# A change to a kernel

A Trainium2 kernel in Tile. Each change is traced through the code before it is run; then its result is given, and at the end why.

## The inputs

From the reference program:

~~~python
D_MODEL = 1024
BATCH = 1
SEQ = 4096
DEPTH = 1
DEC_BATCH = 8
DEC_SEQ = 1
PAST_LEN = 4096
PAGE_SIZE = 128
A_HEADS = 4
A_DK = 128
A_DV = 128
A_WIDTH = A_HEADS * A_DV
A_QKV = 3 * A_WIDTH
CONV_W = 4
CHUNK = 64
B_HEADS = 8
B_KV_HEADS = 2
B_HD = 64
B_GROUP = B_HEADS // B_KV_HEADS
B_WIDTH = B_HEADS * B_HD
B_KV_WIDTH = B_KV_HEADS * B_HD
WINDOW = 128
BLOCK = 128
ROPE_THETA = 10000.0
MIX_WIDTH = A_WIDTH + B_WIDTH
DEEPNORM_ALPHA = (2 * DEPTH) ** 0.25
DEEPNORM_BETA = (8 * DEPTH) ** -0.25
LN_EPS = 1e-5
RMS_EPS = 1e-6
L2_EPS = 1e-6
OFF_A_QKV = 0
OFF_A_Z = OFF_A_QKV + A_QKV
OFF_A_BETA = OFF_A_Z + A_WIDTH
OFF_A_DECAY = OFF_A_BETA + A_HEADS
OFF_B_Q = OFF_A_DECAY + A_HEADS
OFF_B_K = OFF_B_Q + B_WIDTH
OFF_B_V = OFF_B_K + B_KV_WIDTH
OFF_B_Z = OFF_B_V + B_KV_WIDTH
PROJ_COLS = OFF_B_Z + B_WIDTH
kernel_name = "hymba_gdn_swa_sink_decode_step"
~~~

The reference program's inputs, by name, type and shape:

~~~text
x_prompt: float32 [1, 4096, 1024]
x_sample: float32 [8, 1, 1024]
state_conv: float32 [1, 8, 3, 1536]
state_delta: float32 [1, 8, 4, 128, 128]
cache_swa_k: float32 [1, 8, 128, 2, 64]
cache_swa_v: float32 [1, 8, 128, 2, 64]
c_prompt: float32 [1, 1024]
c_sample: float32 [8, 1024]
w_ada: float32 [1, 1024, 3072]
b_ada: float32 [1, 3072]
w_in: float32 [1, 1024, 3336]
conv_w: float32 [1, 4, 1536]
a_log: float32 [1, 4]
dt_bias: float32 [1, 4]
norm_a: float32 [1, 128]
sinks: float32 [1, 8]
w_out: float32 [1, 1024, 1024]
ln_g: float32 [1, 1024]
ln_b: float32 [1, 1024]
~~~

## The kernel

This version passes the check below. Parts that the changes do not touch are left out, as marked.

~~~python
import numpy as np
import concourse.bass as bass
import concourse.tile as tile
import concourse.bacc as bacc
from concourse import mybir
from concourse.bass_utils import run_bass_kernel_spmd
from contextlib import ExitStack
F32 = mybir.dt.float32
F16 = mybir.dt.float16
BF16 = mybir.dt.bfloat16
AF = mybir.ActivationFunctionType
ALU = mybir.AluOpType
PSUM = bass.MemoryType.PSUM
DRAM = bass.MemoryType.DRAM
D = 1024
NB = 8
OFF_AZ = 1536
OFF_BD = 2048
OFF_BQ = 2056
OFF_BK = 2568
OFF_BZ = 2824
WS = 64.0
IWS = 1.0 / WS
ALPHA = 2.0 ** 0.25
# ... lines 25 to 27 left out
OUTS = ["y_prompt", "y_sample", "conv_p", "delta_p", "swa_k_p", "swa_v_p",
        "conv_s", "delta_s", "swa_k_s", "swa_v_s"]
def body(ctx, tc, I, O, seq):
    nc = tc.nc
    NS = seq // 256
    NT = seq // 128
    pe, act, dve, pool, sp = nc.tensor, nc.scalar, nc.vector, nc.gpsimd, nc.sync
    def mm(out, l, r, st=True, sp_=True):
        pe.matmul(out, l, r, start=st, stop=sp_)
    cst = ctx.enter_context(tc.tile_pool(name="cst", bufs=1))
    dr = ctx.enter_context(tc.tile_pool(name="dr", bufs=1, space=DRAM))
    cf = cst.tile([128, 704], F32, name="cf")
    act.dma_start(cf, I["cf"])
    ident = cf[:, 0:128]
    ones = cf[:, 256:384]
    lv0 = cf[:, 384:640]
    c16 = cst.tile([128, 256], F16, name="c16")
    pool.dma_start(c16, I["c16"])
    id16 = c16[:, 0:128]
    triU = c16[:, 128:256]
    cb = cst.tile([128, 256], BF16, name="cb")
    dve.tensor_copy(cb[:, 0:128], ident)
    dve.tensor_copy(cb[:, 128:256], cf[:, 128:256])
    idb = cb[:, 0:128]
    negm = cb[:, 128:256]
    half_neg = cf[:, 640:672]
    half_pos = cf[:, 672:704]
    smc = cst.tile([128, 20], F32, name="smc")
    pool.dma_start(smc[:, 0:4], I["a_log"][0:1, :].to_broadcast([128, 4]))
    pool.dma_start(smc[:, 4:8], I["dt_bias"][0:1, :].to_broadcast([128, 4]))
    pool.dma_start(smc[:, 8:16], I["sinks"][0:1, :].to_broadcast([128, 8]))
    nega = cst.tile([128, 4], F32, name="nega")
    act.activation(nega, smc[:, 0:4], AF.Exp)
# ... lines 61 to 63 left out
    shiftT = cst.tile([128, 8, 9], F32, name="shiftT")
    scaleT = cst.tile([128, 8, 9], F32, name="scaleT")
    gateT = cst.tile([128, 8, 9], F32, name="gateT")
    cols = cst.tile([128, 128], F32, name="cols")
    cw64 = cst.tile([128, 12], F32, name="cw64")
    hsT = cst.tile([128, 8, 16], F16, name="hsT")
    fS = cst.tile([128, NT, 4], F32, name="fS")
    msT = cst.tile([128, 8, 8], F32, name="msT")
    def cwj(j, blk):
        return cols[:, 24 + 12 * j + blk:25 + 12 * j + blk]
    normc = cols[:, 72:73]
    hD = dr.tile([NS, 128, 4096], F16, name="hD")
    oD = dr.tile([NT, 128, 512], F32, name="oD")
    wD = dr.tile([6, 2, 128, 1024], F16, name="wD")
    wS = dr.tile([2, 8, 128, 3584], F16, name="wS")
    bD = dr.tile([NT, 128, 512], F32, name="bD")
    D1 = [dr.tile([32, 1024], F32, name=f"D1_{i}") for i in range(2)]
    D2 = [dr.tile([32, 1024], F32, name=f"D2_{i}") for i in range(2)]
    wv = I["w_in"][0].rearrange("(k p) c -> p k c", p=128)
    av = I["w_ada"][0].rearrange("(k p) c -> p k c", p=128)
    def softplus_ops(t, x, out, shape, nm):
        ab = t.tile(shape, F32, name=nm + "ab", bufs=2)
        dve.scalar_tensor_tensor(ab, x, -1.0, x, op0=ALU.mult, op1=ALU.max)
        u = t.tile(shape, F32, name=nm + "u", bufs=2)
        act.activation(u, ab, AF.Exp, scale=-1.0)
        p = t.tile(shape, F32, name=nm + "p", bufs=2)
        dve.tensor_scalar(p, u, LOG1P[-1], None, op0=ALU.mult)
        for c in LOG1P[-2::-1]:
            dve.scalar_tensor_tensor(p, p, c, u, op0=ALU.add, op1=ALU.mult)
        dve.scalar_tensor_tensor(out, x, 0.0, p, op0=ALU.max, op1=ALU.add)
    hpx = ctx.enter_context(ExitStack())
    hp = hpx.enter_context(tc.tile_pool(name="hp", bufs=2))
    with ExitStack() as p1:
        w1a = p1.enter_context(tc.tile_pool(name="w1a", bufs=1))
        w1b = p1.enter_context(tc.tile_pool(name="w1b", bufs=1))
        wf = p1.enter_context(tc.tile_pool(name="wf", bufs=2))
        w1p = p1.enter_context(tc.tile_pool(name="w1p", bufs=1))
        stg = p1.enter_context(tc.tile_pool(name="stg", bufs=2))
        wk = p1.enter_context(tc.tile_pool(name="wk", bufs=2))
        sml = p1.enter_context(tc.tile_pool(name="sml", bufs=2))
        pga = p1.enter_context(tc.tile_pool(name="pga", bufs=1, space=PSUM))
        pxt = p1.enter_context(tc.tile_pool(name="pxt", bufs=1, space=PSUM))
        pst = p1.enter_context(tc.tile_pool(name="pst", bufs=1, space=PSUM))
        pj = p1.enter_context(tc.tile_pool(name="pj", bufs=2, space=PSUM))
        pgi = p1.enter_context(tc.tile_pool(name="pgi", bufs=3, space=PSUM))
        def tr_ps(shape, dt=F32):
            return pst.tile(shape, dt, name="tr")
        def xt_ps(shape, dt=F32):
            return pxt.tile(shape, dt, name="xt")
        def load_x(s):
            xs = []
            for a in range(2):
                x = wf.tile([128, D], F32, name="x", bufs=2)
                sp.dma_start(x, I["x_prompt"][0, s * 256 + a * 128:s * 256 + (a + 1) * 128, :])
                xs.append(x)
            return xs
        def xt_tr(xs, pools, kps=range(4)):
            out = []
            for kp, p in zip(kps, pools):
                ps = p.tile([128, 2, 256], F32, name={id(pxt): "xt", id(pj): "pj"}.get(id(p), "tr"))
                for kk in range(2):
                    k = 2 * kp + kk
                    for a in range(2):
                        pe.transpose(ps[:, kk, a * 128:(a + 1) * 128], xs[a][:, k * 128:(k + 1) * 128], ident)
                out.append(ps)
            return out
        nbig = [0]
        def big():
            nbig[0] += 1
            return wk.tile([128, 1024], F32, name=("Aqk", "Kd", "Vn")[nbig[0] % 3], bufs=2)
        def ada(i):
            st = big()
            sp.dma_start(st, I["w_ada"][0, i // 2 * 128:i // 2 * 128 + 128, i % 2 * 1024:i % 2 * 1024 + 1024])
            return st
        adas = [ada(i) for i in range(6)]
        rows = wf.tile([128, 128], F32, name="dec", bufs=2)
# ... lines 140 to 143 left out
        crow = wf.tile([9, D], F32, name="th", bufs=1)
        act.dma_start(crow[0:1, :], I["c_prompt"])
        act.dma_start(crow[1:9, :], I["c_sample"])
        xs_rows = wk.tile([8, D], F32, name="U", bufs=1)
        sp.dma_start(xs_rows, I["x_sample"].rearrange("b o d -> (b o) d"))
        xs = load_x(0)
        ps = tr_ps([128, 8, 9])
        for k in range(8):
            pe.transpose(ps[:, k, :], crow[:, k * 128:(k + 1) * 128], ident[0:9, 0:9])
        cT = w1p.tile([128, 8, 9], F32, name="cT")
        dve.tensor_copy(cT, ps)
        cT16 = w1p.tile([128, 2, 8, 9], F16, name="cT16")
        dve.tensor_copy(cT16[:, 0], cT)
        dve.tensor_sub(cT16[:, 1], cT, cT16[:, 0])
        ps = tr_ps([128, 128])
        pe.transpose(ps, rows, ident)
        dve.tensor_copy(cols, ps)
        dve.tensor_scalar(cw64, cols[:, 60:72], IWS, None, op0=ALU.mult)
        def gate_cols():
            part, dst, one = 2, gateT, 1.0
            for blk in range(8):
                cc = part * 8 + blk
                ps = xt_ps([128, 9])
                for hf in range(2):
                    st = stg.tile([128, 4, 256], F32, name="stg")[:, 0:2].rearrange("p a (b c) -> p (a b) c", c=128)
                    sp.dma_start(st, av[:, 4 * hf:4 * hf + 4, cc * 128:(cc + 1) * 128])
                    for k in range(4):
                        mm(ps, st[:, k, :], cT[:, 4 * hf + k, :], hf + k == 0, hf + k == 4)
                dve.tensor_scalar(dst[:, blk, :], ps, cols[:, cc:cc + 1], one, op0=ALU.add, op1=ALU.add)
                yield
        def split(dst_h, dst_l, src):
            act.activation(dst_h, src, AF.Copy, scale=WS)
            dve.scalar_tensor_tensor(dst_l, src, WS, dst_h, op0=ALU.mult, op1=ALU.subtract)
        rps = [pgi.tile([9, 512], F32, name="pgi") for _ in range(3)] + [pga.tile([9, 512], F32, name="pga")]
        xp = xt_tr(xs, (pj, pj, pxt, pst))
        for k in range(8):
            w16 = wk.tile([128, 2, 2, 1024], F16, name="kqv", bufs=2)
            for z in range(2):
                st = adas[2 * k + z] if 2 * k + z < 6 else ada(2 * k + z)
                split(w16[:, z, 0], w16[:, z, 1], st)
                for ci, wi in ((0, 0), (1, 0), (0, 1)):
                    for q in range(2):
                        mm(rps[2 * z + q], cT16[:, ci, k, :], w16[:, z, wi, q * 512:(q + 1) * 512],
                           k == 0 and ci + wi == 0, k == 7 and wi == 1)
        arow = wk.tile([9, 2048], F32, name="kqv", bufs=2)
        for q in range(4):
            if q % 2 == 0:
                act.activation(arow[:, q * 512:(q + 1) * 512], rps[q], AF.Copy, scale=IWS)
            else:
                dve.tensor_scalar(arow[:, q * 512:(q + 1) * 512], rps[q], IWS, None, op0=ALU.mult)
        ps = pgi.tile([128, 16, 9], F32, name="pgi")
        for b in range(16):
            pe.transpose(ps[:, b, :], arow[:, b * 128:(b + 1) * 128], ident[0:9, 0:9])
# ... lines 197 to 199 left out
        ps = pgi.tile([128, 8, 8], F32, name="pgi")
        for k in range(8):
            pe.transpose(ps[:, k, :], xs_rows[:, k * 128:(k + 1) * 128], ident[0:8, 0:8])
        hs32 = wk.tile([128, 8, 8], F32, name="ut", bufs=1)
        dve.tensor_mul(hs32, ps, scaleT[:, :, 1:9])
# ... lines 205 to 208 left out
        def load_w1(g):
            t = (w1a if g < 8 else w1b).tile([128, 2, 8, 128], F16, name=f"w1_{g}")
            st = big().rearrange("p (k c) -> p k c", k=8)
            sp.dma_start(st, wv[:, :, g * 128:(g + 1) * 128])
            split(t[:, 0], t[:, 1], st)
            w1[g] = t
        wbd = w1p.tile([128, 8, 16], F16, name="wbd")
        wbd32 = wk.tile([128, 8, 8], F32, name="r", bufs=1)
        def load_bd():
            sp.dma_start(wbd32, wv[:, :, OFF_BD:OFF_BD + 8])
            split(wbd[:, :, 0:8], wbd[:, :, 8:16], wbd32)
        hist = w1p.tile([128, 12, 3], F32, name="hist")
        dve.memset(hist, 0.0)
        S = w1p.tile([128, 4, 128], F32, name="S")
        dve.memset(S, 0.0)
        VTd = [w1p.tile([128, 8, 128], F32, name=f"VTd{i}") for i in range(1)]
        XE = [w1p.tile([128, 2, 4, 128], F16, name=f"XE{i}") for i in range(1)]
        XZ = [w1p.tile([128, 2, 4, 128], F16, name=f"XZ{i}") for i in range(1)]
        V64 = [w1p.tile([128, 2, 4, 64], F16, name=f"V64{i}") for i in range(1)]
        VR = [w1p.tile([128, 2, 4, 64], F16, name=f"VR{i}") for i in range(1)]
        for t in VTd + XE + XZ + V64 + VR:
            pool.memset(t, 0.0)
        def xt(s, xs, pre=()):
            hT = hp.tile([128, 2, 8, 256], F16, name="hT", bufs=2)
            for kp in range(4):
                ps = pre[kp] if kp < len(pre) else xt_tr(xs, (pxt,), (kp,))[0]
                h32 = wf.tile([128, 2, 256], F32, name="h32", bufs=2)
                for kk in range(2):
                    k = 2 * kp + kk
                    if pre and kk == 1:
                        dve.tensor_scalar(h32[:, kk], ps[:, kk], scaleT[:, k, 0:1], shiftT[:, k, 0:1],
                                          op0=ALU.mult, op1=ALU.add)
# ... lines 241 to 247 left out
        def front(s, hT, ahead):
# ... lines 249 to 254 left out
            bdS = sml.tile([128, 2, 16], F32, name="bdS")
            act.activation(bdS, bd, AF.Copy, scale=IWS)
            x8 = sml.tile([128, 2, 8], F32, name="x8")
            dve.tensor_add(x8, bdS[:, :, 0:8], bdS[:, :, 8:16])
            be = sml.tile([128, 2, 4], F32, name="be")
            act.activation(be, x8[:, :, 0:4], AF.Tanh, scale=0.5)
            dve.tensor_scalar(be, be, 1.0, 0.5, op0=ALU.add, op1=ALU.mult)
            xd = sml.tile([128, 2, 4], F32, name="xd")
            dve.tensor_add(xd, x8[:, :, 4:8], dtb[:, None, :].to_broadcast([128, 2, 4]))
            g = sml.tile([128, 2, 4], F32, name="g")
# ... lines 265 to 267 left out
            g16 = sml.tile([128, 2, 8], F16, name="g16")
# ... lines 269 to 274 left out
            G = sml.tile([128, 4, 8], F32, name="G")
# ... lines 276 to 278 left out
            eGl = sml.tile([128, 2, 4], F32, name="eGl")
            decs = []
            for c in range(2):
                dec = wf.tile([128, 4, 128], F32, name="dec", bufs=2)
                pg = pga.tile([128, 4, 128], F32, name="pga")
# ... lines 284 to 293 left out
            kqv = wk.tile([128, 8, 256], F32, name="kqv", bufs=2)
            vv = wf.tile([128, 4, 256], F32, name="vv", bufs=1)
            U = wk.tile([128, 8, 128], F32, name="U", bufs=1)
            U16 = wk.tile([128, 2, 8, 128], F16, name="U16", bufs=1)
            Aqk = wk.tile([128, 8, 128], F32, name="Aqk", bufs=2)
            Kd = wk.tile([128, 8, 128], F32, name="Kd", bufs=2)
            Vn = wk.tile([128, 8, 128], F32, name="Vn", bufs=2)
            sse = sml.tile([128, 2, 8], F32, name="sse")
            sc = sml.tile([128, 6, 8], F32, name="sc")
            junk = wf.tile([128, 128], F32, name="junk", bufs=1)
            def group(grp, dst):
                for pr in range(2):
                    b0 = grp * 4 + pr * 2
                    u = wf.tile([128, 2, 259], F32, name="u", bufs=3)
                    pool.tensor_copy(u[:, :, 0:3], hist[:, b0:b0 + 2, :])
                    ps = pj.tile([128, 2, 256], F32, name="pj")
                    for b2 in range(2):
                        n = 0
                        w = w1[b0 + b2]
                        for k in range(8):
                            for wi, hi in ((0, 0), (0, 1), (1, 0)):
                                mm(ps[:, b2, :], w[:, wi, k, :], hT[:, hi, k, :], n == 0, n == 23)
                                n += 1
                    act.activation(u[:, :, 3:259], ps, AF.Copy, scale=IWS)
                    for b2 in range(2):
# ... lines 319 to 321 left out
                        for j in range(3):
                            dve.scalar_tensor_tensor(d, u[:, b2, j:j + 256], cwj(j, blk), d,
                                                     op0=ALU.mult, op1=ALU.add)
                    pool.tensor_copy(hist[:, b0:b0 + 2, :], u[:, :, 256:259])
                th = wf.tile([128, 4, 256], F32, name="th", bufs=1)
                act.activation(th, dst, AF.Tanh, scale=0.5)
                dve.scalar_tensor_tensor(dst, th, 1.0, dst, op0=ALU.add, op1=ALU.mult)
            group(1, kqv[:, 4:8])
            for c in range(2):
                pk = tr_ps([128, 4, 128])
                for h in range(4):
                    pe.transpose(pk[:, h, :], kqv[:, 4 + h, c * 128:(c + 1) * 128], ident)
                for h in range(4):
                    m = 4 * c + h
# ... lines 336 to 338 left out
            dve.tensor_scalar(sc[:, 5], sse[:, 1], 0.25, None, op0=ALU.mult)
            pool.tensor_tensor(sc[:, 0], sc[:, 5], half_pos[:, 0:8], op=ALU.pow)
            dve.reciprocal(sc[:, 1], sse[:, 1])
            dve.tensor_mul(sc[:, 2], be.rearrange("p a b -> p (a b)"), sc[:, 1])
# ... lines 343 to 345 left out
            for c in range(2):
                cs = slice(c * 128, (c + 1) * 128)
                for hp in range(2):
                    pa = pga.tile([128, 2, 2, 128], F32, name="pga")
# ... lines 350 to 378 left out
        def lanes(s, U):
# ... lines 380 to 384 left out
            LU = w1p.tile([128, 32, 32], F32, name="LU", bufs=1)
            for cg in range(4):
                sp.dma_start(LU[32 * cg:32 * cg + 32].rearrange("p a b -> p (a b)"), d1)
            LV = w1p.tile([128, 8, 32], F32, name="LV", bufs=1)
            dve.tensor_copy(LV.rearrange("p a b -> p (a b)"), lv0)
            lt = w1p.tile([128, 8, 32], F32, name="lt", bufs=1)
# ... lines 391 to 404 left out
            vt16 = w1p.tile([128, 2, 8, 2, 32], F16, name="vt16")
# ... lines 406 to 410 left out
        def gdn_inv(c, U16, vt, vt16):
            V = wk.tile([128, 4, 128], F32, name="V", bufs=2)
            Vo = wk.tile([128, 2, 4, 2, 32], F16, name="Vo", bufs=1)
            xe, xz, v64, vr = XE[0], XZ[0], V64[0], VR[0]
            m0 = 4 * c
            def mm3(out, l, r):
                for n, (a, b) in enumerate(P3):
                    mm(out, l(a), r(b), n == 0, n == 2)
            def sub(dst, src):
                act.activation(dst[0], src, AF.Copy)
                dve.tensor_sub(dst[1], src, dst[0])
            pb = pgi.tile([128, 4, 128], F32, name="pgi")
# ... lines 423 to 427 left out
            px = pgi.tile([128, 4, 2, 32], F32, name="pgi")
# ... lines 429 to 431 left out
            pv = pgi.tile([128, 4, 2, 32], F32, name="pgi")
# ... lines 433 to 437 left out
            pt = pgi.tile([128, 4, 128], F32, name="pgi")
# ... lines 439 to 441 left out
            p2 = pgi.tile([128, 4, 64], F32, name="pgi")
# ... lines 443 to 445 left out
            p3 = pgi.tile([128, 4, 64], F32, name="pgi")
# ... lines 447 to 450 left out
        def gdn_c(s, c, kqv, G, sc, Aqk, Kd, Vn, eGl, V):
            cs = slice(c * 128, (c + 1) * 128)
            m0 = 4 * c
            pk = pgi.tile([128, 4, 128], F32, name="pgi")
            for h in range(4):
                mm(pk[:, h, :], kqv[:, 4 + h, cs], S[:, h, :])
            r = wk.tile([128, 4, 128], F32, name="r", bufs=1)
# ... lines 458 to 460 left out
            pq = pgi.tile([128, 4, 128], F32, name="pgi")
            for h in range(4):
                mm(pq[:, h, :], kqv[:, h, cs], S[:, h, :])
            oq = wk.tile([128, 4, 128], F32, name="oq", bufs=2)
            for h in range(4):
                act.activation(oq[:, h, :], pq[:, h, :], AF.Copy, scale=G[:, 0, m0 + h:m0 + h + 1])
            pw = pgi.tile([128, 4, 128], F32, name="pgi")
            for h in range(4):
                mm(pw[:, h, :], V[:, h, :], r[:, h, :])
            ut = wk.tile([128, 4, 128], F32, name="ut", bufs=1)
            dve.tensor_mul(ut, pw, sc[:, 2, m0:m0 + 4][:, :, None].to_broadcast([128, 4, 128]))
            pS = pgi.tile([128, 4, 128], F32, name="pgi")
# ... lines 473 to 477 left out
            po = pgi.tile([128, 4, 128], F32, name="pgi")
# ... lines 479 to 482 left out
            ss = sml.tile([128, 4], F32, name="ss")
# ... lines 484 to 488 left out
        def prep(i):
            i, hf = divmod(i, 2)
            st = stg.tile([128, 4, 256], F32, name="stg")[:, 0:2].rearrange("p a (b c) -> p (a b) c", c=128)
            sp.dma_start(st, wv[:, 4 * hf:4 * hf + 4, OFF_BQ + 128 * i:OFF_BQ + 128 * i + 128])
            t = stg.tile([128, 4, 2, 256], F16, name="wt", bufs=1)
            t2 = t[:, 0:2].rearrange("p a b (c d) -> p a (b c) d", d=128)
            split(t2[:, 0], t2[:, 1], st)
            sp.dma_start(wD[i, hf], t2.rearrange("p a k c -> p (a k c)"))
        def prep_s(i):
            blk, r = divmod(i, 8)
            u, kp = divmod(r, 2)
            b = stg.tile([128, 4, 256], F32, name="stg")
# ... lines 501 to 519 left out
            t = stg.tile([128, 3, 256], F32, name="stt", bufs=1)
            def split_s(w, src):
                act.activation(w[:, :, 0], src, AF.Copy)
                pool.tensor_tensor(w[:, :, 1], src, w[:, :, 0], op=ALU.subtract)
            def diff(o, x, y):
                pool.tensor_tensor(o, x, y, op=ALU.subtract)
# ... lines 526 to 529 left out
            w = stg.tile([128, 4, 2, 256], F16, name="wt", bufs=1)
            split_s(w, b)
            sp.dma_start(wS[blk, r][:, 0:2048], w.rearrange("p a b c -> p (a b c)"))
            w = stg.tile([128, 4, 2, 256], F16, name="wt", bufs=1)
            split_s(w[:, 0:3], t)
            sp.dma_start(wS[blk, r][:, 2048:3584], w[:, 0:3].rearrange("p a b c -> p (a b c)"))
        def dec_a():
# ... lines 537 to 544 left out
            ul = dt_.tile([128, 12, 8], F32, name="ul", bufs=1)
            us = dt_.tile([128, 12, 8], F32, name="us", bufs=1)
# ... lines 547 to 553 left out
            bds = dt_.tile([8, 16], F32, name="bds", bufs=1)
            act.activation(bds, bd, AF.Copy, scale=IWS)
            bdx = dt_.tile([8, 8, 8], F32, name="bdx", bufs=1)
            b8 = dt_.tile([8, 8], F32, name="b8", bufs=1)
# ... lines 558 to 561 left out
            be = dt_.tile([128, 4, 8], F32, name="dbe", bufs=1)
            act.activation(be, rp[:, 0:4, :], AF.Tanh, scale=0.5)
            dve.tensor_scalar(be, be, 1.0, 0.5, op0=ALU.add, op1=ALU.mult)
            xd = dt_.tile([128, 4, 8], F32, name="dxd", bufs=1)
            dve.tensor_add(xd, rp[:, 4:8, :], dtb[:, :, None].to_broadcast([128, 4, 8]))
            g = dt_.tile([128, 4, 8], F32, name="dg", bufs=1)
            softplus_ops(sml, xd, g, [128, 4, 8], "dsp")
            dve.tensor_mul(g, g, nega[:, :, None].to_broadcast([128, 4, 8]))
            eg = dt_.tile([128, 4, 8], F32, name="deg", bufs=1)
            act.activation(eg, g, AF.Exp)
            yield
            crs = [wf.tile([24, 1024], F32, name="x", bufs=2) for _ in range(2)]
# ... lines 574 to 580 left out
            cbuf = dt_.tile([128, 12, 8, 3], F32, name="cbuf", bufs=1)
            act.activation(cbuf.rearrange("p a b j -> p a (b j)"), cps, AF.Copy)
            y = dt_.tile([128, 12, 8], F32, name="dy", bufs=1)
            y2 = dt_.tile([128, 12, 8], F32, name="dy2", bufs=1)
# ... lines 585 to 592 left out
            cns = [wf.tile([8, 1024], F32, name="x", bufs=2) for _ in range(2)]
# ... lines 594 to 601 left out
            sqp = dt_.tile([128, 12, 8], F32, name="dsq", bufs=1)
# ... lines 603 to 605 left out
            rn = dt_.tile([64, 2], F32, name="drn", bufs=1)
# ... lines 607 to 610 left out
            kq = dt_.tile([128, 4, 8, 2], F32, name="dkq", bufs=1)
# ... lines 612 to 614 left out
            prod = dt_.tile([128, 4, 8], F32, name="dprod", bufs=1)
# ... lines 616 to 618 left out
            qk = dt_.tile([128, 4, 8], F32, name="dqk", bufs=1)
            dve.tensor_copy(qk, qkp)
            oT = dt_.tile([128, 4, 8], F32, name="doT", bufs=1)
            yield
            for b in range(8):
                Sb = wk.tile([128, 4, 128], F32, name="Sb", bufs=1)
# ... lines 625 to 628 left out
                t1 = sml.tile([128, 4], F32, name="dt1")
                dl = sml.tile([128, 4], F32, name="ddl")
# ... lines 631 to 646 left out
            osq = dt_.tile([128, 4, 8], F32, name="dosq", bufs=1)
# ... lines 648 to 650 left out
            of = dt_.tile([32, 2], F32, name="dof", bufs=1)
# ... lines 652 to 664 left out
        def ahead(s):
            if s < NS:
                nxt[0] = xt(s, load_x(s))
# ... lines 668 to 687 left out
        hr = w1p.tile([36, 128], F32, name="hr")
# ... lines 689 to 691 left out
    with ExitStack() as p2:
        wzp = p2.enter_context(tc.tile_pool(name="wzp", bufs=1, side="right", **W2))
        wz = wzp.tile([128, 8, 7, 2, 2, 128], F16, name="wz")
        lnp = p2.enter_context(tc.tile_pool(name="lnp", bufs=1, side="right", **W2))
        gateB = lnp.tile([128, D], F32, name="gateB")
        lng = lnp.tile([128, D], F32, name="lng")
        lnb = lnp.tile([128, D], F32, name="lnb")
        zt = lnp.tile([128, 8, 8], F32, name="ezt")
        p2a = p2.enter_context(ExitStack())
        w2a = p2a.enter_context(tc.tile_pool(name="w2a", bufs=1, **W2))
        wa = p2a.enter_context(tc.tile_pool(name="wa", bufs=2, **W2))
        wk = p2a.enter_context(tc.tile_pool(name="wk2", bufs=2, **W2))
        sml = p2a.enter_context(tc.tile_pool(name="sml2", bufs=2, **W2))
        pst = p2.enter_context(tc.tile_pool(name="pst2", bufs=2, side="right", space=PSUM, **W2))
        pso = p2a.enter_context(tc.tile_pool(name="pso", bufs=1, side="right", space=PSUM, **W2))
        pss = p2a.enter_context(tc.tile_pool(name="pss", bufs=2, side="right", space=PSUM, **W2))
        pjx = p2a.enter_context(ExitStack())
        ptq = pjx.enter_context(tc.tile_pool(name="ptq", bufs=1, space=PSUM, **W2))
        pj = pjx.enter_context(tc.tile_pool(name="pj2", bufs=2, space=PSUM, **W2))
        def tr_ps(shape, dt=F32):
            return pst.tile(shape, dt, name="tr")
        def load2(s):
            hT = hp.tile([128, 2, 8, 256], F16, name="hT", bufs=2)
            sp.dma_start(hT.rearrange("p a k t -> p (a k t)"), hD[s])
            return hT
        hTs = [load2(0)]
        wkv, wq = [w2a.tile([128, n, 2, 2, 4, 128], F16, name=nm) for n, nm in ((2, "wkv"), (4, "wq"))]
        for w, u0, n in ((wkv, 4, 2), (wq, 0, 4)):
            sp.dma_start(w.rearrange("p u f a k c -> p u f (a k c)"), wD[u0:u0 + n].rearrange("u f p x -> p u f x"))
        swam = w2a.tile([128, 256], F32, name="swam")
        sp.dma_start(swam, I["swam"])
        def rope(dst, src, cs, n, nh, t):
            cb_ = cs[0:n, None, None, 0:32].to_broadcast([n, nh, 2, 32])
            sb_ = cs[0:n, None, 32:64].to_broadcast([n, nh, 32])
            dve.tensor_mul(dst, src, cb_)
            dve.tensor_mul(t[:, :, 0, :], src[:, :, 1, :], sb_)
            dve.tensor_mul(t[:, :, 1, :], src[:, :, 0, :], sb_)
            dve.tensor_sub(dst[:, :, 0, :], dst[:, :, 0, :], t[:, :, 0, :])
            dve.tensor_add(dst[:, :, 1, :], dst[:, :, 1, :], t[:, :, 1, :])
        kv16 = {}
        def tile2(i, hT):
            a = i % 2
            ts = slice(a * 128, (a + 1) * 128)
            cs = sml.tile([128, 64], F32, name="cs")
            sp.dma_start(cs, I["rope"][i * 128:(i + 1) * 128, :])
            def prj(dst, w):
                n = 0
                for k in range(8):
                    for hi, wi in ((0, 0), (0, 1), (1, 0)):
                        mm(dst.rearrange("p (u c) -> p u c", c=128), hT[:, hi, k, ts], w[:, :, k // 4, wi, k % 4, :],
                           n == 0, n == 23)
                        n += 1
            pkv = pj.tile([128, 2, 2, 64], F32, name="pj")
            prj(pkv.rearrange("p a b c -> p (a b c)"), wkv)
            pq = pj.tile([128, 8, 2, 32], F32, name="pj")
            prj(pq.rearrange("p a b c -> p (a b c)"), wq)
            kr = wa.tile([128, 2, 2, 32], F32, name="kr", bufs=1)
            kt = wa.tile([128, 2, 2, 32], F32, name="kt", bufs=1)
            rope(kr, pkv[:, 0].rearrange("p a (b c) -> p a b c", b=2), cs, 128, 2, kt)
            v = wa.tile([128, 2, 64], F32, name="v", bufs=1)
            act.activation(v, pkv[:, 1], AF.Copy, scale=IWS)
            v16 = wa.tile([128, 2, 2, 64], F16, name="v16", bufs=4)
# ... lines 754 to 756 left out
            ks = wa.tile([128, 2, 2, 2, 64], F16, name="ks", bufs=1)
# ... lines 758 to 763 left out
            pkt = ptq.tile([128, 4, 128], F16, name="tq")
            for z in range(4):
                pe.transpose(pkt[:, z, :], ks[:, z // 2, z % 2].rearrange("p a b -> p (a b)"), id16)
            kT = wa.tile([128, 2, 2, 128], F16, name="kT", bufs=3)
            act.activation(kT.rearrange("p a b c -> p (a b) c"), pkt, AF.Copy)
            qr = wa.tile([128, 8, 2, 32], F32, name="qr", bufs=1)
            qt = wa.tile([128, 8, 2, 32], F32, name="qt", bufs=1)
            rope(qr, pq, cs, 128, 8, qt)
            qs = wa.tile([128, 8, 2, 64], F16, name="qs", bufs=1)
# ... lines 773 to 775 left out
            pqt = ptq.tile([128, 8, 128], F16, name="tq")
            for h in range(8):
                pe.transpose(pqt[:, h, :], qs[:, h].rearrange("p a b -> p (a b)"), id16)
            qT = wa.tile([128, 8, 128], F16, name="qT", bufs=2)
# ... lines 780 to 784 left out
            Sm = wk.tile([128, 8, 256], F32, name="Sm", bufs=1)
            mx = sml.tile([128, 8], F32, name="mx")
            for hq in range(4):
                pS = pss.tile([128, 2, 256], F32, name="pS")
# ... lines 789 to 801 left out
            nm = sml.tile([128, 8], F32, name="nm")
            dve.tensor_scalar(nm, mx, -1.0, None, op0=ALU.mult)
            sm_ = sml.tile([128, 8], F32, name="sm")
# ... lines 805 to 807 left out
            es = sml.tile([128, 8], F32, name="es")
# ... lines 809 to 811 left out
            ri = sml.tile([128, 8], F32, name="ri")
            dve.reciprocal(ri, sm_)
            yield
            po = pso.tile([128, 8, 64], F32, name="po")
            for h in range(8):
                kv = h // 4
                if h % 2 == 0:
# ... lines 819 to 822 left out
                    PT = wk.tile([128, 2, 2, 2, 128], F16, name="PT", bufs=2)
# ... lines 824 to 833 left out
            ob = wk.tile([128, 4, 2, 64], F32, name="ob", bufs=2)
# ... lines 835 to 837 left out
        def chan(dst, wts):
            n = len(wts)
            for j, (wh, wl, k) in enumerate(wts):
                mm(dst, wh, hsT[:, k, :], j == 0, False)
            for j, (wh, wl, k) in enumerate(wts):
                mm(dst[:, 0:8], wl, hsT[:, k, 0:8], False, j == n - 1)
        def dec_b1(T):
# ... lines 845 to 850 left out
            tl = T.tile([128, 6, 8], F32, name="etl")
            pr = T.tile([128, 6, 8], F32, name="epr")
            act.activation(tl, ps[:, :, 8:16], AF.Copy, scale=IWS)
            dve.scalar_tensor_tensor(pr, ps[:, :, 0:8], IWS, tl, op0=ALU.mult, op1=ALU.add)
            rs_ = T.tile([8, 6, 128], F32, name="ers")
# ... lines 856 to 860 left out
            cs = T.tile([8, 64], F32, name="ecs")
            sp.dma_start(cs, I["rope"][seq:seq + 1, :].to_broadcast([8, 64]))
            qr = wa.tile([8, 8, 2, 32], F32, name="qr", bufs=1)
            kr = T.tile([8, 2, 2, 32], F32, name="ekr")
            t_ = wa.tile([8, 8, 2, 32], F32, name="qt", bufs=1)
            rope(qr, rs_[:, 0:4].rearrange("p a (b c d) -> p (a b) c d", b=2, c=2), cs, 8, 8, t_)
            rope(kr, rs_[:, 4].rearrange("p (b c d) -> p b c d", b=2, c=2), cs, 8, 2, t_[:, 0:2])
            vr = T.tile([8, 128], F32, name="evr")
# ... lines 869 to 871 left out
            qv = T.tile([8, 4, 2, 64], F32, name="eqv")
# ... lines 873 to 876 left out
            Qz = T.tile([128, 576], F32, name="eQz")
# ... lines 878 to 884 left out
            kn = T.tile([128, 8], F32, name="ekn")
            dve.tensor_copy(kn, pk_)
            yield
            ps_s = pso.tile([64, 129], F32, name="po")
            Vc = T.tile([128, 8, 128], F32, name="eVc")
            for b in range(8):
                kc = T.tile([128, 128], F32, name="ekc", bufs=2)
# ... lines 892 to 895 left out
                kT = T.tile([128, 129], F32, name="ekT", bufs=2)
# ... lines 897 to 899 left out
            sk = T.tile([64, 1], F32, name="esk")
            for b in range(8):
                sp.dma_start(sk[8 * b:8 * b + 8, :], I["sinks"].rearrange("o h -> h o"))
            P = T.tile([64, 129], F32, name="eP")
            dve.tensor_scalar(P, ps_s, 0.125, None, op0=ALU.mult)
            mx = T.tile([64, 4], F32, name="emx")
# ... lines 906 to 917 left out
            PT = T.tile([128, 2, 64], F32, name="ePT")
            dve.tensor_copy(PT, ppt)
            pov = pso.tile([128, 64], F32, name="po")
            for b in range(8):
                mm(pov[:, 8 * b:8 * b + 8], Vc[:, b, :], PT[:, 0, 8 * b:8 * b + 8])
            ob = T.tile([128, 8, 8], F32, name="eob")
# ... lines 924 to 930 left out
        def start2(i):
            if i < NT:
                if i % 2 == 0 and i > 0:
                    hTs[0] = load2(i // 2)
                tiles[i] = tile2(i, hTs[0])
                next(tiles[i])
        def loadS(w, blk):
            sp.dma_start(w.rearrange("p r q a k c -> p r (q a k c)"), wS[blk].rearrange("r p x -> p r x"))
        B11, T3, B21, B22, T1, T2, T4 = range(7)
        def tmp():
            return s2.tile([128, 4, 128], F32, name="t", bufs=4)
        def ztmp():
            return zp.tile([128, 4, 128], F32, name="zt3", bufs=3)
        def split3(src, pool_):
            q = pool_.tile([128, 2, 4, 128], F16, name="S", bufs=4)
            act.activation(q[:, 0], src, AF.Copy)
            dve.tensor_sub(q[:, 1], src, q[:, 0])
            return q
        def padd(o, x, y, sgn):
            pool.tensor_tensor(o, x, y, op=ALU.add if sgn > 0 else ALU.subtract)
        def block(W, A11, A12, A22, S, done, last=False):
            def prod(A, q):
                dst = ppp.tile([128, 512], F32, name="pp")
                n = 0
                for k in range(4):
                    for hi, wi in ((0, 0), (0, 1), (1, 0)):
                        mm(dst.rearrange("p (u c) -> p u c", c=128), A[:, hi, k, :], W[:, k // 2::2, q, wi, k % 2, :],
                           n == 0, n == 11)
                        n += 1
                return dst
            def ut():
                return zp.tile([128, 512], F32, name="u", bufs=4)
# ... lines 963 to 993 left out
        def layer_norm(r, n, last, eps=1e-5):
            st = sml.tile([128, 2, 6], F32, name="bst")
            mv = sml.tile([128, 2], F32, name="bmv")
# ... lines 997 to 999 left out
            rs = sml.tile([128, 2], F32, name="rs")
# ... lines 1001 to 1009 left out
        def z_sums(s):
            hT = zp.tile([128, 2, 8, 256], F16, name="hT2", bufs=1)
            sp.dma_start(hT.rearrange("p a k t -> p (a k t)"), hD[s])
            def A(t, k, hl):
                return hT[:, hl, 4 * k:4 * k + 4, 128 * t:128 * t + 128]
# ... lines 1015 to 1033 left out
        def z_block(s):
            z = zq[s] = {}
            def done(t, ch, src):
                zs = z[t, ch] = zp.tile([128, 512], F32, name="zs", bufs=4)
                act.activation(zs, src, AF.Silu, scale=IWS)
            block(wz, *hq.pop(s), done)
        def load_o(s):
            o = []
            for t in range(2):
                oa = zp.tile([128, 512], F32, name="oa", bufs=2)
                sp.dma_start(oa, oD[2 * s + t])
                ob = zp.tile([128, 4, 2, 64], F32, name="ob", bufs=2)
                sp.dma_start(ob.rearrange("p j a d -> p (j a d)"), bD[2 * s + t])
                o.append((oa, ob))
            oq_[s] = o
        def mixes(s):
            z = zq.pop(s)
            m = []
            for t, (oa, ob) in enumerate(oq_.pop(s)):
                for h in range(4):
                    hs = slice(h * 128, (h + 1) * 128)
                    dve.scalar_tensor_tensor(oa[:, hs], oa[:, hs], fS[:, 2 * s + t, h:h + 1], z[t, 0][:, hs],
                                             op0=ALU.mult, op1=ALU.mult)
                dve.tensor_mul(ob, ob, z[t, 1].rearrange("p (a j d) -> p j a d", a=2, j=4))
                m.append((oa, ob.rearrange("p j a d -> p (j a d)")))
            return m
        def mix_quads(m, last=False):
            f, A = {}, {}
            sp_ = zp if last else s2
            if last:
                spare = zp.tile([128, 2, 8, 256], F16, name="hT2", bufs=1).rearrange("p a k t -> p (a k t)")
            for t, c in ((1, 0), (1, 1), (0, 0), (0, 1)):
# ... lines 1066 to 1070 left out
                if (t, c) != (1, 0):
                    if last:
                        q = spare[:, 1024 * len(A):1024 * len(A) + 1024].rearrange("p (a k t) -> p a k t", a=2, k=4)
                    else:
                        q = s2.tile([128, 2, 4, 128], F16, name="A", bufs=3)
# ... lines 1076 to 1087 left out
        def out_block(s, Q):
            x = {}
            last = s == NS - 1
            for t in (0, 1):
                for c in range(2):
                    x[t, c] = (zp.tile([128, 512], F32, name="zs", bufs=4) if last else
                               s2.tile([128, 512], F32, name="x3", bufs=4))
# ... lines 1095 to 1097 left out
            def done(t, ch, C):
                (dve if last else pool).tensor_tensor(C, C, gateB[:, 512 * ch:512 * ch + 512], op=ALU.mult)
                dve.scalar_tensor_tensor(x[t, ch], x[t, ch], ALPHA, C, op0=ALU.mult, op1=ALU.add)
                got.append((t, ch))
                if (t, 1 - ch) in got:
                    layer_norm((x[t, 0], x[t, 1]), 128, last and t == 0)
                    for c in range(2):
                        sp.dma_start(O["y_prompt"][0, s * 256 + 128 * t:s * 256 + 128 * t + 128,
                                                   512 * c:512 * c + 512], x[t, c])
            block(wo, *Q, done, last)
        def dec_b2():
            def q4(W, b, qs_, rows, cols):
                return [(W[:, 2 * b + k // 2, q, 0, k % 2, cols], W[:, 2 * b + k // 2, q, 1, k % 2, cols], 4 * r + k)
                        for q, r in zip(qs_, rows) for k in range(4)]
# ... lines 1112 to 1120 left out
            tl = sml.tile([128, 8, 8], F32, name="etl2", bufs=1)
            pr = sml.tile([128, 8, 8], F32, name="epr2", bufs=1)
# ... lines 1123 to 1126 left out
            m16 = sml.tile([128, 8, 16], F16, name="em16", bufs=1)
# ... lines 1128 to 1142 left out
            for q in range(2):
                qsl = slice(q * 512, (q + 1) * 512)
                xr = s2.tile([8, 512], F32, name="x3", bufs=4)
                sp.dma_start(xr, I["x_sample"].rearrange("b o d -> (b o) d")[:, qsl])
                p_ = tr_ps([8, 4, 128])
                for b in range(4):
                    pe.transpose(p_[:, b, :], tl[:, 4 * q + b, :], ident)
                dve.scalar_tensor_tensor(xr, xr, ALPHA, p_.rearrange("p a b -> p (a b)"), op0=ALU.mult, op1=ALU.add)
                r.append(xr)
# ... lines 1152 to 1159 left out
        dec = dec_b1(decp.enter_context(tc.tile_pool(name="decp", bufs=1, side="right", **W2)))
        for i in range(NT):
            next(tiles[i])
            start2(i + 2)
            next(tiles.pop(i), None)
            if i >= 2 and dec is not None:
                if next(dec, 0) == 0:
                    dec = None
                    decp.close()
            if i == 2:
# ... lines 1170 to 1172 left out
                for q in range(2):
                    gp = tr_ps([128, 4, 128])
                    for b in range(4):
                        mm(gp[:, b, :], gateT[:, 4 * q + b, 0:1].to_broadcast([128, 128]), ident)
                    act.activation(gateB[:, q * 512:(q + 1) * 512], gp.rearrange("p a b -> p (a b)"), AF.Copy,
                                   scale=IWS)
            if i == max(NT - 4, 2):
# ... lines 1180 to 1183 left out
                zp = p2.enter_context(tc.tile_pool(name="zp", bufs=1, side="right", **W2))
# ... lines 1185 to 1187 left out
        with ExitStack() as px:
            ppp = px.enter_context(tc.tile_pool(name="ppz", bufs=3, space=PSUM, **W2))
# ... lines 1190 to 1192 left out
        wop = p2.enter_context(tc.tile_pool(name="wop", bufs=1, **W2))
        wo = wop.tile([128, 8, 7, 2, 2, 128], F16, name="wo")
        loadS(wo, 1)
        s2 = p2.enter_context(tc.tile_pool(name="s2", bufs=1, **W2))
        sml = p2.enter_context(tc.tile_pool(name="sml3", bufs=2, **W2))
        ppp = p2.enter_context(tc.tile_pool(name="ppp", bufs=6, space=PSUM, **W2))
# ... lines 1199 to 1203 left out
        Q = mix_quads(m)
        for s in range(NS):
# ... lines 1206 to 1216 left out
            Q = Qn
            if s >= min(1, NS - 1):
                next(dec, None)
        for _ in dec:
            pass
def host_consts(seq):
    cf = np.zeros((128, 704), np.float32)
    i = np.arange(128)
    cf[:, 0:128] = np.eye(128)
    cf[:, 128:256] = np.where(i[:, None] > i[None, :], -1e30, 0.0)
    cf[:, 256:384] = 1.0
    lane = np.zeros((128, 8, 32), np.float32)
    for p in range(128):
        for jj in range(8):
            lane[p, jj, 4 * jj + p // 32] = 1.0
    cf[:, 384:640] = lane.reshape(128, 256)
    cf[:, 640:672] = -0.5
    cf[:, 672:704] = 0.5
    swam = np.zeros((128, 256), np.float32)
    swam[:, 0:128] = np.where(i[None, :] >= i[:, None], 0.0, -1e30)
    swam[:, 128:256] = np.where(i[None, :] <= i[:, None], 0.0, -1e30)
    c16 = np.zeros((128, 256), np.float16)
    c16[:, 0:128] = np.eye(128)
    c16[:, 128:256] = i[:, None] <= i[None, :]
    half = 32
    inv = np.float32(1.0) / (10000.0 ** (np.arange(half) / half)).astype(np.float32)
    pos = np.concatenate([np.arange(seq), [4096]]).astype(np.float32)
    ang = (pos[:, None] * inv[None, :].astype(np.float32)).astype(np.float32)
    rope = np.concatenate([np.cos(ang), np.sin(ang)], 1).astype(np.float32) * np.float32(IWS)
    return {"cf": cf, "c16": c16, "rope": rope, "swam": swam}
def kernel(**inputs):
    arrays = {k: np.ascontiguousarray(v) for k, v in inputs.items()}
    seq = arrays["x_prompt"].shape[1]
    shapes = {"y_prompt": arrays["x_prompt"].shape, "y_sample": arrays["x_sample"].shape,
# ... lines 1251 to 1256 left out
    I, feed = {}, {}
    for k, v in arrays.items():
        feed[f"in_{k}_dram"] = v
        I[k] = nc.dram_tensor(f"in_{k}_dram", v.shape, mybir.dt.from_np(v.dtype), kind="ExternalInput").ap()
    O = {k: nc.dram_tensor(f"out_{k}_dram", shapes[k], F32, kind="ExternalOutput").ap() for k in OUTS}
# ... lines 1262 to 1267 left out
~~~

## The check

Each version is built for the chip and then run in the instruction-level simulator with its race detector on. The run must end, and the outputs must be finite and agree with the reference within bounds. A version can fail by a data race, a semaphore race, a deadlock, NaN or inf, wrong values, a read of memory that it has not written, or a refusal by the build. The simulator fills memory that was never written with NaN and refuses most reads of bytes that still belong to an earlier tile. Tile gives a tile its slot at its first write; tiles of one tag take their slots in the order in which the code first writes them, while other ready work may be reordered; a deadlock over slots is found when the kernel is built.

## Change 1, to the kernel above

~~~diff
--- before.py
+++ after.py
@@ -36,8 +36,9 @@
         pe.matmul(out, l, r, start=st, stop=sp_)
     cst = ctx.enter_context(tc.tile_pool(name="cst", bufs=1))
     dr = ctx.enter_context(tc.tile_pool(name="dr", bufs=1, space=DRAM))
-    cf = cst.tile([128, 704], F32, name="cf")
-    act.dma_start(cf, I["cf"])
+    cf = cst.tile([128, 713], F32, name="cf")
+    act.dma_start(cf[:, 0:128], I["cf"][:, 0:128])
+    pool.dma_start(cf[:, 128:], I["cf"][:, 128:])
     ident = cf[:, 0:128]
     ones = cf[:, 256:384]
     lv0 = cf[:, 384:640]
@@ -136,14 +137,14 @@
             sp.dma_start(st, I["w_ada"][0, i // 2 * 128:i // 2 * 128 + 128, i % 2 * 1024:i % 2 * 1024 + 1024])
             return st
         adas = [ada(i) for i in range(6)]
+        crow = wf.tile([9, D], F32, name="th", bufs=1)
+        act.dma_start(crow[0:1, :], I["c_prompt"])
+        act.dma_start(crow[1:9, :], I["c_sample"])
         rows = wf.tile([128, 128], F32, name="dec", bufs=2)
         dve.memset(rows, 0.0)
         act.dma_start(rows[0:24, :], I["b_ada"][0].rearrange("(a b) -> a b", b=128))
         act.dma_start(rows[24:72, :], I["conv_w"][0].rearrange("j (a b) -> (j a) b", b=128))
         act.dma_start(rows[72:73, :], I["norm_a"])
-        crow = wf.tile([9, D], F32, name="th", bufs=1)
-        act.dma_start(crow[0:1, :], I["c_prompt"])
-        act.dma_start(crow[1:9, :], I["c_sample"])
         xs_rows = wk.tile([8, D], F32, name="U", bufs=1)
         sp.dma_start(xs_rows, I["x_sample"].rearrange("b o d -> (b o) d"))
         xs = load_x(0)
@@ -152,9 +153,9 @@
             pe.transpose(ps[:, k, :], crow[:, k * 128:(k + 1) * 128], ident[0:9, 0:9])
         cT = w1p.tile([128, 8, 9], F32, name="cT")
         dve.tensor_copy(cT, ps)
-        cT16 = w1p.tile([128, 2, 8, 9], F16, name="cT16")
-        dve.tensor_copy(cT16[:, 0], cT)
-        dve.tensor_sub(cT16[:, 1], cT, cT16[:, 0])
+        cT16 = w1p.tile([128, 8, 18], F16, name="cT16")
+        dve.tensor_copy(cT16[:, :, 0:9], cT)
+        dve.tensor_sub(cT16[:, :, 9:18], cT, cT16[:, :, 0:9])
         ps = tr_ps([128, 128])
         pe.transpose(ps, rows, ident)
         dve.tensor_copy(cols, ps)
@@ -174,18 +175,18 @@
         def split(dst_h, dst_l, src):
             act.activation(dst_h, src, AF.Copy, scale=WS)
             dve.scalar_tensor_tensor(dst_l, src, WS, dst_h, op0=ALU.mult, op1=ALU.subtract)
-        rps = [pgi.tile([9, 512], F32, name="pgi") for _ in range(3)] + [pga.tile([9, 512], F32, name="pga")]
+        rps = [pgi.tile([18, 512], F32, name="pgi") for _ in range(3)] + [pga.tile([18, 512], F32, name="pga")]
         xp = xt_tr(xs, (pj, pj, pxt, pst))
         for k in range(8):
             w16 = wk.tile([128, 2, 2, 1024], F16, name="kqv", bufs=2)
             for z in range(2):
                 st = adas[2 * k + z] if 2 * k + z < 6 else ada(2 * k + z)
                 split(w16[:, z, 0], w16[:, z, 1], st)
-                for ci, wi in ((0, 0), (1, 0), (0, 1)):
+                for wi, m in ((0, 18), (1, 9)):
                     for q in range(2):
-                        mm(rps[2 * z + q], cT16[:, ci, k, :], w16[:, z, wi, q * 512:(q + 1) * 512],
-                           k == 0 and ci + wi == 0, k == 7 and wi == 1)
-        arow = wk.tile([9, 2048], F32, name="kqv", bufs=2)
+                        mm(rps[2 * z + q][0:m], cT16[:, k, 0:m], w16[:, z, wi, q * 512:(q + 1) * 512],
+                           k + wi == 0, k == 7 and wi == 1)
+        arow = wk.tile([18, 2048], F32, name="kqv", bufs=2)
         for q in range(4):
             if q % 2 == 0:
                 act.activation(arow[:, q * 512:(q + 1) * 512], rps[q], AF.Copy, scale=IWS)
@@ -193,7 +194,7 @@
                 dve.tensor_scalar(arow[:, q * 512:(q + 1) * 512], rps[q], IWS, None, op0=ALU.mult)
         ps = pgi.tile([128, 16, 9], F32, name="pgi")
         for b in range(16):
-            pe.transpose(ps[:, b, :], arow[:, b * 128:(b + 1) * 128], ident[0:9, 0:9])
+            mm(ps[:, b, :], arow[:, b * 128:(b + 1) * 128], cf[0:18, 704:713])
         dve.tensor_add(shiftT, ps[:, 0:8, :], cols[:, 0:8, None].to_broadcast([128, 8, 9]))
         dve.scalar_tensor_tensor(scaleT, ps[:, 8:16, :], 1.0, cols[:, 8:16, None].to_broadcast([128, 8, 9]),
                                  op0=ALU.add, op1=ALU.add)
@@ -1220,7 +1221,9 @@
         for _ in dec:
             pass
 def host_consts(seq):
-    cf = np.zeros((128, 704), np.float32)
+    cf = np.zeros((128, 713), np.float32)
+    cf[0:9, 704:713] = np.eye(9)
+    cf[9:18, 704:713] = np.eye(9)
     i = np.arange(128)
     cf[:, 0:128] = np.eye(128)
     cf[:, 128:256] = np.where(i[:, None] > i[None, :], -1e30, 0.0)
~~~

### Trace

1. Hunks in order.
 - `cf` grows from 704 to 713 columns. Its load splits in two: `act` brings columns 0:128 and `pool` brings 128:713.
 - `crow` (tag "th", one slot) and its two `act` DMAs move ahead of `rows` (tag "dec").
 - `cT16` becomes [128, 8, 18] F16, with the high part in 0:9 and the low part in 9:18.
 - `rps` tiles become [18, 512], in three "pgi" banks and one "pga" bank. The matmul loop becomes `for wi, m in ((0, 18), (1, 9))` with start `k + wi == 0`.
 - `arow` (tag "kqv") becomes [18, 2048].
 - Sixteen transposes become `mm(ps[:, b, :], arow[...], cf[0:18, 704:713])`.
 - `host_consts` builds 713 columns, with `np.eye(9)` in rows 0:9 and in rows 9:18 of columns 704:713.

2. Coverage of the `cf` load. The two DMAs write columns 0..127 and 128..712, which meet without gap or overlap. The DRAM side comes from `nc.dram_tensor(..., v.shape, ...)`, so its width follows the array rather than a literal. `host_consts` makes [128, 713]. The later assignments there end at `cf[:, 672:704] = 0.5`, so they leave the new 9 columns alone. Lines 1251 to 1256, which merge the host constants, are left out.

3. Could a reader of `cf` run after only one of the two DMAs? The first readers are `dve.tensor_copy(cb[:, 0:128], ident)`, fed by the `act` DMA, and `dve.tensor_copy(cb[:, 128:256], cf[:, 128:256])`, fed by the `pool` DMA. Two DMAs have no order between them, as the Trainium skill's page on DMA states, so each reader needs its own wait. All of this lies in tiles of `cst`, and Tile records each write and draws a wait for every read that overlaps it. `half_pos`, `ones`, `lv0` and `cf[0:18, 704:713]` overlap the second write only. Neither DMA casts (F32 to F32), and neither transposes, so both issuing engines are allowed. The question closes on the tracked accesses.

4. Space. `cf` goes from 2816 to 2852 bytes per partition, at most 64 bytes more after padding. `cT16` holds 2·8·9·2 = 288 bytes before and 8·18·2 = 288 after. `arow` stays at 2048·4 = 8192 bytes, the same as `w16` with 2·2·1024·2 = 8192 in tag "kqv". The `rps` tiles still take 512·4 = 2048 bytes, one bank each. The SBUF total cannot be formed from the printed lines, and the growth is tiny.

5. Moved `crow`. Tag "th" has one slot, and `crow` is still its first tile; the next is `th` in `group`, much later. `rows` is still the first "dec" tile. The tags differ, so exchanging the two creates no new slot order. The memset of `rows` still precedes its three DMAs and the transpose that reads all 128 rows. `crow` rows 0 and 1:9 are both filled, and the transposes read `ident[0:9, 0:9]`, which the `act` DMA brought. No cycle arises.

6. `cT16`. `dve.tensor_copy(cT16[:, :, 0:9], cT)` has shape [128, 8, 9] on both sides. The subtraction reads those rounded values and writes 9:18. Both operate in SBUF from partition 0. All 144 elements per partition are written before `cT16[:, k, 0:m]` is read. For k = 7 the slice starts at byte 252, a multiple of 2, so the F16 operand is aligned. The printed lines show no other reader in the old [128, 2, 8, 9] form; `gate_cols` uses `cT`.

7. The matmul loop by hand, for bank `rps[0]` (z = 0, q = 0).
 - k = 0, wi = 0: the stationary operand is [128, 18] and the moving one [128, 512] high weights. Start is true, so rows 0:18 are overwritten: chi·whi in 0:9, clo·whi in 9:18.
 - k = 0, wi = 1: m = 9, start is `0 + 1 == 0`, false. Rows 0:9 add chi·wlo.
 - k = 3: both matmuls have start false; 18 rows add, then 9 rows add.
 - k = 7, wi = 1: stop is true, with rows 0:9 only.
 Each of the four indices 2z + q receives exactly one start, in its own bank, so no start clears another group.

8. Does the 9-row write disturb rows 9:18 of the open group? The Trainium skill's PSUM page says the bits act per 32-partition quadrant and column, while data on partitions not written stays. Rows 0:18 lie in one quadrant. The k = 0 write had set every column's bit and put valid data in all 18 rows, so k = 1 adds correctly under a per-element or per-quadrant reading of the bits. A bit set again by the 9-row write changes nothing.

9. Rows 9:18 never get a matmul with stop true. Could the evacuation read go wrong? The same page states that `last_mm` behaves as flags 0x0 and has no observable effect, and that a synchronised read inside a group is allowed. The copy out reads `rps[q]` whole and depends on all the matmuls that wrote the tile, including the final 9-row one. A builder check on stop by row is unknown behaviour and no printed line shows one, so it carries only residual risk.

10. Evacuation. `act.activation(arow[:, q * 512:(q + 1) * 512], rps[q], ...)` and the `dve` twin are [18, 512] on both sides. All 18 rows are finite, and q = 0..3 fills 2048 columns. Next comes `ps = pgi.tile([128, 16, 9])`, the fourth "pgi" tile with 3 slots. It waits for one of `rps[0]` to `rps[2]` to be released; the last reader of `rps[0]` is the q = 0 activation. The matmuls into `ps` wait on `arow` anyway, so no wait runs backwards.

11. The folding matmul. lhsT is `arow[:, b * 128:(b + 1) * 128]`, [18, 128], and rhs is [18, 9], both F32 in SBUF starting at partition 0. The contraction is 18 and the output [128, 9]. Output column j is row j plus row 9 + j of `arow`, that is chi·whi + chi·wlo + clo·whi, the three products of the old loop. For b = 15 the columns are 1920:2048 and the output occupies floats 135:144, inside one bank. Each has start true, which clears bits but keeps the data of earlier b; none accumulates later, so all 16 blocks survive.

12. Consumers: `shiftT` reads `ps[:, 0:8, :]` and `scaleT` reads `ps[:, 8:16, :]`, with layout unchanged. Scaling is also unchanged, WS in `split` and IWS in the copy out. Only the summation order differs, at fp32 rounding level.

13. Weighing. No fault was found on the printed lines. The riskiest new access is the whole-tile read of `rps[q]` including rows 9:18, which are outside the last matmul of the group. The line `mm(rps[2 * z + q][0:m], cT16[:, k, 0:m], ...)` with m = 18 at every wi = 0 closes it, and the doubled identity in `cf[0:18, 704:713]` folds it correctly. The forecast is that the version should pass, with a small remainder for the unseen space total and a possible check on stop flags.

Verdict before the run: it passes the check (chance of passing: 92 in 100).

### Result

The version passed the check.

## Why change 1 passed

A near version read memory that it had not written, or went out of bounds:

~~~text
RuntimeError: Attempt to read data for sbuf tensor cf_60 (id: 6) accessed memory that's uninitialized
~~~

From that version to this one:

~~~diff
--- before.py
+++ after.py
@@ -39,4 +39,5 @@
     cf = cst.tile([128, 713], F32, name="cf")
     act.dma_start(cf[:, 0:128], I["cf"][:, 0:128])
+    pool.dma_start(cf[:, 128:], I["cf"][:, 128:])
     ident = cf[:, 0:128]
     ones = cf[:, 256:384]
@@ -145,5 +146,4 @@
         act.dma_start(rows[24:72, :], I["conv_w"][0].rearrange("j (a b) -> (j a) b", b=128))
         act.dma_start(rows[72:73, :], I["norm_a"])
-        act.dma_start(cf[:, 128:], I["cf"][:, 128:])
         xs_rows = wk.tile([8, D], F32, name="U", bufs=1)
         sp.dma_start(xs_rows, I["x_sample"].rearrange("b o d -> (b o) d"))
~~~

The easiest place to break was the split load of `cf`. Columns 128:713 now have their own DMA, and `dve.tensor_copy(cb[:, 128:256], cf[:, 128:256])` reads part of them soon after. `pool.dma_start(cf[:, 128:], I["cf"][:, 128:])` stands directly after the first half's DMA, before every printed reader. Tile builds its dependences from the accesses in the order the code makes them, so the reader waits for that write. The rule comes from the description of Tile's access tracking, not from a numbered skill page.

The near version loaded the same columns through `act`, but only after the DMA of `norm_a` into `rows`. The `cb` copy had then already been traced with no writer before it, so the late DMA could only be ordered after the read. The message names `cf_60` as uninitialized. It does not name the reader; the `cb` copy is the likely one. What cured it is the earlier place in the code; whether `act` in that same place would also do is not run.

The other new read, `cf[0:18, 704:713]`, comes much later and is covered by the same DMA. The 18-row sums hold because every `wi = 0` matmul writes all 18 rows, and the two stacked `np.eye(9)` add row j to row 9 + j.

On a chip. No chip run of this version is shown, and a pass in the simulator leaves that open.

The trace in hindsight. The forecast was right. Step 3 decided it: each read of `cf` waits for the DMA covering its columns. It did not state that the write must also come before the read in the code, which is what the near version shows. Steps 6 to 11 settle the arithmetic, and their numbers recount correctly: 144 elements, byte offset 252, one start per bank, floats 135:144. The run settles, for the simulator and the build, the doubts of steps 4 and 9 about space and about rows 9:18 lacking a last stop. Step 2 noted the left-out merge of the host constants; the pass settles that too. Step 13 ranked the `rps` read as riskiest, while the near failure lay in the `cf` load.

To carry over. When one constant load is split into column ranges under Tile, check that each range's DMA stands in the code before the first read of those columns, since a write traced later cannot supply an earlier read.
